# A change to a kernel

A Trainium2 kernel in raw Bass. Each change is traced through the code before it is run; then its result is given, and at the end why.

## The inputs

From the reference program:

~~~python
D_MODEL = 1024
BATCH = 1
SEQ = 512
DEPTH = 1
DEC_BATCH = 8
DEC_SEQ = 8
PAST_LEN = 1024
PAGE_SIZE = 128
HEAD_DIM = 64
N_HEADS = D_MODEL // (2 * HEAD_DIM)
N_KV_HEADS = N_HEADS // 2
KV_GROUP = N_HEADS // N_KV_HEADS
ATTN_WIDTH = N_HEADS * HEAD_DIM
KV_WIDTH = N_KV_HEADS * HEAD_DIM
N_IDX_HEADS = 8
IDX_DIM = 64
TOPK_MAX = 256
Q_BLOCK = 128
ROPE_THETA = 10000.0
POOL_WINDOWS = (2, 4, 8, 16)
N_POOL_GROUPS = len(POOL_WINDOWS)
POOL_WIDTH = D_MODEL // 2
POOL_GROUP = POOL_WIDTH // N_POOL_GROUPS
POOL_HIST = max(POOL_WINDOWS) - 1
N_GROUPS = 4
EXPERTS_PER_GROUP = 8
N_EXPERTS = N_GROUPS * EXPERTS_PER_GROUP
TOP_K = 2
D_EXPERT = D_MODEL // 2
MOE_BLOCK = 128
RMS_EPS = 1e-6
SEGMENTS = (ATTN_WIDTH, KV_WIDTH, KV_WIDTH, N_IDX_HEADS * IDX_DIM, IDX_DIM, N_IDX_HEADS,
            POOL_WIDTH, D_MODEL, D_MODEL)
PROJ_WIDTH = sum(SEGMENTS)
kernel_name = 'dsa_pool_gated_hmoe_step'
~~~

The reference program's inputs, by name, type and shape:

~~~text
x_prompt: float32 [1, 512, 1024]
x_sample: float32 [8, 8, 1024]
cache_k: float32 [1, 80, 128, 4, 64]
cache_v: float32 [1, 80, 128, 4, 64]
cache_idx_k: float32 [1, 80, 128, 64]
state_pool: float32 [1, 8, 15, 512]
page_table: int32 [8, 8]
attn_norm_g: float32 [1, 1024]
w_in: float32 [1, 1024, 4168]
w_pool: float32 [1, 4, 128, 128]
pool_scale: float32 [1, 512]
w_branch_attn: float32 [1, 512, 1024]
w_branch_pool: float32 [1, 512, 1024]
w_out: float32 [1, 1024, 1024]
ffn_norm_g: float32 [1, 1024]
w_router_group: float32 [1, 1024, 4]
b_router_group: float32 [1, 4]
w_router_expert: float32 [1, 1024, 32]
b_router_expert: float32 [1, 32]
w_exp_gate: float32 [1, 32, 1024, 512]
w_exp_up: float32 [1, 32, 1024, 512]
w_exp_down: float32 [1, 32, 512, 1024]
final_norm_g: float32 [1024]
~~~

## The kernel

This version passes the check below. Parts that the changes do not touch are left out, as marked.

~~~python
import numpy as np
from contextlib import ExitStack
import concourse.bass as bass
from concourse import mybir
F32 = mybir.dt.float32
BF16 = mybir.dt.bfloat16
I32 = mybir.dt.int32
ALU = mybir.AluOpType
ACT = mybir.ActivationFunctionType
AX = mybir.AxisListType.X
P = 128
D = 1024
KD = D // P
# ... lines 14 to 22 left out
TILES = 5
# ... lines 24 to 29 left out
UW = D // 2
EG, EPG = 4, 8
NE = EG * EPG
DE = D // 2
KE = DE // P
# ... lines 35 to 53 left out
def constants():
# ... lines 55 to 65 left out
    cur, prev, first, new, hist = [], [], [], [], []
    for w in WINDOWS:
# ... lines 68 to 70 left out
        first.append(inside / np.minimum(t_out + 1, w) - (t_in == t_out))
# ... lines 72 to 77 left out
    for name, m in (("bandcur", cur), ("bandprev", prev), ("bandfirst", first),
                    ("bandnew", new), ("bandhist", hist)):
        parts[name] = np.concatenate(m, axis=1)
    parts["newcausal"] = np.where(np.arange(DS)[None, :] <= t_in % DS, 0.0, -NEG)
# ... lines 82 to 87 left out
    parts["causal"] = np.where(t_out <= t_in, 0.0, -NEG)
# ... lines 89 to 92 left out
    parts["tri"] = (t_in < t_out) * 1.0
# ... lines 94 to 97 left out
    parts["rowx"] = np.where(parts["tok"] < NT, 2 * parts["tok"] - ABSENT, 0)
    parts["lift"] = ABSENT + t_in // CAP
    parts["half"] = t_in // CAP
# ... lines 101 to 105 left out
    where, at = {}, 0
    for name, a in parts.items():
        where[name] = (at, a.shape[1])
        at += a.shape[1]
    return where, np.concatenate([np.asarray(a, np.float32) for a in parts.values()], axis=1)
def program(nc, consts, where, x_prompt, x_sample, cache_k, cache_v, cache_idx_k, state_pool, page_table,
            attn_norm_g, w_in, w_pool, pool_scale, w_branch_attn, w_branch_pool, w_out, ffn_norm_g,
            w_router_group, b_router_group, w_router_expert, b_router_expert,
            w_exp_gate, w_exp_up, w_exp_down, final_norm_g,
# ... lines 115 to 132 left out
    with ctx:
        AW = 53200
        arena = ctx.enter_context(nc.sbuf_tensor("arena", [P, AW], F32))
        psum = ctx.enter_context(nc.psum_tensor("psum", [P, 8 * 512], F32))
        sems = {}
        def sem(name):
            sems[name] = ctx.enter_context(nc.semaphore(name))
            return sems[name]
        def at(off, *dims, rows=P):
            n = int(np.prod(dims))
            assert off + n <= AW, (off, dims)
            v = arena[0:rows, off:off + n]
            if len(dims) == 2:
                return v.rearrange("p (a b) -> p a b", b=dims[1])
            if len(dims) == 3:
                return v.rearrange("p (a b c) -> p a b c", b=dims[1], c=dims[2])
            return v
        def const(name, rows=P):
            o, n = where[name]
# ... lines 152 to 154 left out
        cst_w = sum(n for _, n in where.values())
# ... lines 156 to 161 left out
        assert cst_w <= XNT - 80
# ... lines 163 to 165 left out
        zrow = at(AW - 512, 512)
# ... lines 167 to 187 left out
        KIR = o
# ... lines 189 to 208 left out
        ZB = o
# ... lines 210 to 216 left out
        assert PR >= ZA and o <= ZB - 2 * NT
# ... lines 218 to 221 left out
        assert o <= ZB
        o = ZB
        xin = [at(ZB + i * D, D) for i in range(TILES)]
# ... lines 225 to 230 left out
        squares = at(o, D)
        diag = [at(o + D + s * P, P) for s in range(2)]
# ... lines 233 to 236 left out
        assert o <= AW - 512
        kb = at(ZB, 2, RP * 256)
        vb = at(ZB + 4096, 2, RP * 256)
        kTb = [at(ZB + 8192, 2, LS), kTb1]
        vnew = at(KIR, DB, 256, rows=DS)
        BANDS, GAR = where["bandcur"][0], KIR + 2048
        assert where["causal"][0] >= BANDS + 4 * NT and GAR + 4 * NT <= MP
        sgA = [at(BANDS + k * NT, NT) for k in range(4)] + [at(GAR + k * NT, NT) for k in range(4)]
        gb_raw = [at(ZB - 2 * NT + k * NT, NT) for k in range(2)] + [at(MP, NT)] + [at(QZ + k * NT, NT) for k in range(4)]
        assert NT <= 5 * P
        pgi = arena[0:DB, XNT - 80:XNT - 80 + NPAGE].bitcast(I32)
        pgw = at(SMALL + P, P, rows=DB)
        gidx = at(XNT - 72, 8).bitcast(I32)
        dT = attnT
        rmax, nmax, esum, rsum = (cols[:, 4 * j:4 * j + 4] for j in range(4))
        smax, snmax, ssum, srec = (cols[:, 25 + j:26 + j] for j in range(4))
        o = SMALL
        SG = o
        sgB = [at(o + k * NT, NT) for k in range(KD)]
# ... lines 256 to 267 stand in the diff
        ghot, gsh, gex = (at(o + j * TILES * EG, TILES, EG) for j in range(3)); o += 3 * TILES * EG
# ... lines 269 to 279 stand in the diff
        o = SG + 128
        xs2 = [at(o, D), at(W1 - D, D)]
        xn2 = [at(o + D + s * D, D) for s in range(2)]
        xn2T = [at(o + 3 * D + s * D, KD, P) for s in range(2)]
        wu2 = [at(BANDS, 4, DE), at(GAR, 4, DE)]
        o = SG
        trib = at(o, 64).bitcast(BF16); o += 64
        oneb = at(o, 64).bitcast(BF16); o += 64
        xg = [at(o + s * D, 512) for s in range(2)]; o += 2 * D
        xT = [at(o + s * 512, KD // 2, P) for s in range(2)]; o += 1024
        sg = [at(o + s * 512, DE // 2) for s in range(2)]; o += 1024
        hb = [at(o + s * 512, DE // 2) for s in range(2)]; o += 1024
        hT = [at(o + s * 256, KE // 2, P) for s in range(2)]; o += 512
        yo = [at(W1 - D + s * 512, 512) for s in range(2)]
        onehot = at(SG + 128 + 4 * D, TILES, 2, CAP)
        assert TILES * 2 * CAP <= D and 2 * CAP == P
        sidx2 = arena[:, o:o + 2].bitcast(I32); o += 2
        sidx = [sidx2[:, s:s + 1] for s in range(2)]
        syid = [arena[:, o + s:o + s + 1].bitcast(I32) for s in range(2)]; o += 2
        rowx, rowy = at(o, NE), at(o + NE, NE); o += 2 * NE
        oslot = arena[:, o:o + 1].bitcast(I32); o += 1
        orow = at(o, 1); o += 1
# ... lines 302 to 308 stand in the diff
        yg = [[at(W0 + (TILES * k + i) * D, D) for k in range(2)] for i in range(TILES)]
        yout = [at(W1 + i * D, D) for i in range(TILES)]
        xn2_d = nc.dram_tensor("xn2_d", (2 * NT, D // 2), F32, kind="Internal").ap()
        tab_d = nc.dram_tensor("tab_d", (SLOTS, 1), I32, kind="Internal").ap()
        y_d = nc.dram_tensor("y_d", (SLOTS, D), F32, kind="Internal").ap()
        y_halves = y_d.rearrange("r (h n) -> (r h) n", h=2)
        ident = const("ident")
        tab3 = {n: const(n).rearrange("p (t c) -> p t c", c=HALF) for n in ("cos", "nsin", "sin")}
# ... lines 317 to 320 left out
        S = {n: sem(n) for n in ("""
            const_in tab_in const2_in page_in pg_wide gain_in gain_t wqi_in hist_in wpool_in vnew_in late_in st_ready
            gi_ready sq_done rt_done dg_ready xt_done xn_ready
# ... lines 324 to 330 left out
            y_comb sq3 rt3 rs3 fin_ready y_out part_in sidx_set oh_ready tok_done tok_out sidx_in dvc plc passed y_zero""").split()}
        s_x = [sem(f"x_in{i}") for i in range(TILES)]
        s_y = [sem(f"y_rows_in{i}") for i in range(TILES)]
        s_res = sem("resid_in")
        s_ring = [sem(f"ring_in{s}") for s in range(2)]
        s_rs = [sem(f"roped_stored{s}") for s in range(2)]
        s_idx = sem("idxpage_in")
        s_kin = [sem(f"kpage_in{b}") for b in range(2)]
# ... lines 339 to 346 stand in the diff
        RING_LOADS += [("branch", mg) for mg in range(2)]
        w_out_v = w_out[0].rearrange("(k p) n -> p k n", p=P)
        RING_LOADS += [w_out_v[:, :, 0:512], w_out_v[:, :, 512:1024]]
        R_Q, R_KV, R_U, R_GATES, R_OUT = 0, 1, 2, 3, 9
        ring_total = [0, 0]
        RING_AT = []
        for n, what in enumerate(RING_LOADS):
            ring_total[n % 2] += 80 if isinstance(what, tuple) else 16
# ... lines 355 to 358 left out
        assert PRE <= 8 and EARLY <= 32 and EARLY - 16 <= 2 * len(gb_raw)
# ... lines 360 to 366 left out
        for n, (kind, _) in enumerate(JOBS):
# ... lines 368 to 378 left out
        def _(sp):
            c0 = where["lane"][0] + 1
# ... lines 381 to 384 left out
            c1 = where["bandcur"][0]
            sp.dma_start(arena[:, c0:c1], consts[:, c0:c1]).then_inc(S["tab_in"], 16)
            def load_ring(n):
# ... lines 388 to 390 left out
                if isinstance(what, tuple):
# ... lines 392 to 406 left out
            sp.dma_start(y_d[0:FIRST, :].rearrange("(p r) (h n) -> p (r h) n", p=P, h=2),
                         zrow.unsqueeze(1).to_broadcast([P, 2 * FIRST // P, 512])).then_inc(S["fill_out"], 16)
# ... lines 409 to 416 left out
                sp.dma_start(vnew[:, b, :], vnat[b * DS:(b + 1) * DS, PT_TILES, :]).then_inc(S["vnew_in"], 16)
            for n in range(4, 7):
                load_ring(n)
            sp.wait_ge(S["att_all"], 1)
            stores_done(sp)
            load_ring(7)
            sp.wait_ge(S["gs_done"], len(gb_raw))
            for i in range(TILES):
                sp.dma_start(resid[0:rows_of(i), i, :], x_rows[i]).then_inc(s_res, 16)
            with nc.allow_non_contiguous_dma(reason="router weights and rows for all partitions"):
                sp.dma_start(g2row, ffn_norm_g.to_broadcast([P, D])).then_inc(S["late_in"], 16)
                sp.dma_start(fgrow, final_norm_g.unsqueeze(0).to_broadcast([P, D])).then_inc(S["late_in"], 16)
                sp.dma_start(rbias[:, 0:EG], b_router_group.to_broadcast([P, EG])).then_inc(S["late_in"], 16)
                sp.dma_start(rbias[:, EG:], b_router_expert.to_broadcast([P, NE])).then_inc(S["late_in"], 16)
                sp.wait_ge(S["wr_zero"], 1)
                sp.dma_start(wr[:, :, 0:EG], w_router_group[0].rearrange("(k p) n -> p k n", p=P)).then_inc(S["late_in"], 16)
                sp.dma_start(wr[:, :, EG:EG + NE], w_router_expert[0].rearrange("(k p) n -> p k n", p=P)).then_inc(S["late_in"], 16)
            g_v = w_exp_gate[0].rearrange("e (p k) n -> e p (k n)", k=KD)
            u_v = w_exp_up[0].rearrange("e (p k) n -> e p (k n)", k=KD)
            d_v = w_exp_down[0].rearrange("e (q p t) n -> e p q (t n)", q=2, t=KE // 2)
            def flat(t):
# ... lines 438 to 502 stand in the diff
                sp.wait_ge(S["fin_ready"], i + 1)
                sp.dma_start(y_rows[i], yout[i][0:rows_of(i), :]).then_inc(S["y_out"], 16)
            sp.wait_ge(S["y_out"], 16 * TILES)
            sp.wait_ge(S["fill_out"], 32)
            stores_done(sp)
        @block.tensor
        def _(pe):
# ... lines 510 to 520 left out
            def project(i, w, n, late=None):
                r = rows_of(i)
                b = j_bank()
                for k in range(KD):
# ... lines 525 to 527 left out
                    if split_rows(i, n):
                        for half in range(2):
                            last = pe.matmul(bank(b, n // 2, slice(64 * half, 64 * half + 64)), lhs, w[:, k, n // 2 * half:n // 2 * half + n // 2],
# ... lines 531 to 536 left out
            def qi_product(i):
# ... lines 538 to 540 left out
                for k in range(KD):
                    lhs = xnT[:, k, i * P:i * P + r]
                    for half in range(2):
                        out = bank(b, QIH, slice(64 * half, 64 * half + 64)) if r == 64 else bank(b + half, QIH)
                        last = pe.matmul(out, lhs, wqi[:, k, QIH * half:QIH * half + QIH], start=(k == 0), stop=(k == KD - 1))
                last.then_inc(S["jp"], 1)
            def turn_x(i):
                r = rows_of(i)
                pe.wait_ge(S["dg_ready"], i + 1)
                for half in range(2):
                    g = 2 * i + half
                    if g >= 2:
                        pe.wait_ge(S["xn_ready"], g - 1)
                    for k in range(4):
                        kk = 4 * half + k
                        last = pe.matmul(bank(g % 2, r, at0=k * P), xin[i][0:r, kk * P:(kk + 1) * P], diag[i % 2][0:r, 0:r], start=True, stop=True)
                    last.then_inc(S["xt_done"], 1)
# ... lines 558 to 562 left out
            for i in range(PT_TILES):
                turn_x(i)
# ... lines 565 to 569 left out
            turn_x(PT_TILES)
# ... lines 571 to 579 left out
            def turn_keys(*tiles):
                pe.wait_ge(S["ki_roped"], tiles[-1] + 1)
                b = t_bank()
                for n, i in enumerate(tiles):
# ... lines 584 to 634 left out
            for bp in range(DB // 2):
# ... lines 636 to 650 left out
                for c, (b, n) in enumerate(((2, 512), (3, 512), (7, DS))):
# ... lines 652 to 655 left out
            for what, slot, first in (("q", R_Q, 4), ("k", R_KV, 9), ("u", R_U, 14)):
                ring_ready(slot)
                for i in range(TILES):
                    if what != "q" or i:
                        project(i, ring[slot % 2], 512)
                    if i == 0:
                        if what == "k":
                            turn(first - 1, 8, NS, NS)
                        elif what == "u":
                            turn(first - 1, 2, NS, P)
                    elif what != "u":
                        turn(first + i - 1, 4 if what == "q" else 2, rows_of(i - 1), P)
# ... lines 668 to 747 left out
            for bp in range(DB // 2):
# ... lines 749 to 762 left out
                for c, n in enumerate((512, 512, DS)):
# ... lines 764 to 816 left out
            for p3 in range(3):
# ... lines 818 to 820 left out
                for m in range((EARLY - 24) // 2 if p3 == 0 else 0, 4):
                    for hh in range(2):
# ... lines 823 to 828 left out
                            g_evac("gate_ev")
                        else:
                            for br, src in enumerate((attnT, poT)):
                                b = g_bank()
                                for k in range(4):
                                    last = pe.matmul(bank(b, HN), w[:, 4 * br + k, m * P:(m + 1) * P], src[:, k, tc], start=(k == 0), stop=(k == 3))
                                last.then_inc(S["g_done"], 1)
                                g_evac("br_ev")
            ring_ready(R_OUT)
            pe.wait_ge(S["m_done"], KD * 2)
            pe.wait_ge(S["late_in"], 96)
            def out_proj(i, half):
                if i >= 2 and half == 0:
                    pe.wait_ge(S["h_add"], i - 1)
                if i == PT_TILES:
                    for k in range(4 * half, 4 * half + 4):
                        for c in range(2):
                            last = pe.matmul(bank(4, 512, slice(64 * c, 64 * c + 64)), sgA[k][:, SEQ:NT], ring[(R_OUT + c) % 2][:, k, :],
                                             start=(k == 0), stop=(k == KD - 1))
                else:
                    for k in range(KD):
                        last = pe.matmul(bank(4 + 2 * (i % 2) + half), sgA[k][:, i * P:(i + 1) * P], ring[(R_OUT + half) % 2][:, k, :],
                                         start=(k == 0), stop=(k == KD - 1))
                if half:
                    last.then_inc(S["h_done"], 1)
            def turn_2(i):
                r = rows_of(i)
                pe.wait_ge(S["h_add"], i + 1)
                for half in range(2):
                    g = 2 * i + half
                    if g >= 2:
                        pe.wait_ge(S["x2e"], g - 1)
                    for k in range(4):
                        kk = 4 * half + k
                        last = pe.transpose(bank(g % 2, r, at0=k * P), resid[0:r, i, kk * P:(kk + 1) * P], ident[0:r, 0:r])
                    last.then_inc(S["x2t"], 1)
            def route(i):
# ... lines 866 to 869 left out
                for k in range(KD):
                    last = pe.matmul(bank(2 + i % 2, P, slice(0, r)), xn2T[i % 2][:, k, 0:r], wr[:, k, :], start=(k == 0), stop=(k == KD - 1))
# ... lines 872 to 899 left out
            for i in range(TILES):
                for k in range(2):
                    for half in range(2):
                        last = pe.matmul(bank(5, NE, slice(CAP * half, CAP * half + CAP)), onehot[:, i, k, :], t32[5 * k][:, i, :],
                                         start=(i == 0 and k == 0), stop=(i == TILES - 1 and k == 1))
            last.then_inc(S["tok_done"], 1)
            def turn_x(m, s, n):
                pe.wait_ge(m["xg_in"], 16 * (n + 1))
                pe.sem_inc(S["passed"], 1)
# ... lines 909 to 929 stand in the diff
                pe.sem_inc(S["passed"], 1)
# ... lines 931 to 975 stand in the diff
                        turn_x(OV, 0, n)
                        gate_up(OV, 0, n)
                        turn_h(OV, 0, n)
                        down(OV, 0, n)
            with pe.Else():
                pe.nop()
        @block.scalar
        def _(act):
# ... lines 984 to 997 left out
            for i in range(TILES):
# ... lines 999 to 1002 left out
                act.activation(rt1[:, i:i + 1], ss1[:, i:i + 1], ACT.Sqrt, bias=eps, scale=1.0 / D).then_inc(S["rt_done"], 1)
# ... lines 1004 to 1172 left out
            for i in range(TILES):
# ... lines 1174 to 1179 left out
                act.activation(rt2[0:r, i:i + 1], ss2[0:r, i:i + 1], ACT.Sqrt, bias=eps[0:r], scale=1.0 / D).then_inc(S["rt2"], 1)
                act.wait_ge(S["rs2"], i + 1)
                act.activation(xs2[i % 2][0:r, :], resid[0:r, i, :], ACT.Copy, scale=rstd2[0:r, i:i + 1]).then_inc(S["xs2_r"], 1)
            for n, (src, dst) in enumerate(((gsh, gex), (vdf, vex))):
                act.wait_ge(S["gexp_in"], n + 1)
                act.activation(dst, src, ACT.Exp).then_inc(S["gexp_out"], 1)
            def take_x(m, s, n):
                act.wait_ge(m["xt_done"], n + 1)
                act.copy(xT[s].rearrange("p k t -> p (k t)"), bank(0)).then_inc(m["xt_ev"], 1)
            def silu(m, s, n):
                act.wait_ge(m["gu_done"], n + 1)
                act.activation(sg[s], bank(2 + s, DE // 2), ACT.Silu).then_inc(m["silu"], 1)
            def take_h(m, s, n):
                act.wait_ge(m["ht_done"], n + 1)
                act.copy(hT[s].rearrange("p k t -> p (k t)"), bank(1, KE * CAP)).then_inc(m["ht_ev"], 1)
            def expert_pair(i, last_pair=False):
                for s in range(2):
                    silu(M[s], s, i)
                    if not (last_pair and s == 1):
                        take_x(M[1 - s], 1 - s, i + s)
                    take_h(M[s], s, i)
            take_x(M[0], 0, 0)
            expert_pair(0)
            with act.Fori(1, NE // 2 - 1) as i:
                expert_pair(i)
            expert_pair(NE // 2 - 1, True)
            act.wait_ge(M[1]["y_done"], NE // 2)
# ... lines 1207 to 1210 left out
            with act.If(over > CAP):
                with act.Fori(0, NE) as e:
                    with act.Fori(0, NB) as b:
                        n = e * NB + b + N0
                        take_x(OV, 0, n)
                        silu(OV, 0, n)
                        take_h(OV, 0, n)
# ... lines 1218 to 1220 left out
            for i in range(TILES):
# ... lines 1222 to 1226 left out
                act.activation(psum[0:r, b:b + D], resid[0:r, i, :], ACT.Square, accum_out=ss3[0:r, i:i + 1]).then_inc(S["sq3"], 1)
                act.wait_ge(S["sq3"], i + 1)
                act.activation(rt3[0:r, i:i + 1], ss3[0:r, i:i + 1], ACT.Sqrt, bias=eps[0:r], scale=1.0 / D).then_inc(S["rt3"], 1)
        @block.vector
        def _(dve):
# ... lines 1232 to 1242 left out
            dve.tensor_copy(pgw.rearrange("b (j g) -> b j g", g=GR), pgi.unsqueeze(2).to_broadcast([DB, NPAGE, GR])).then_inc(S["pg_wide"], 1)
            dve.wait_ge(S["gain_t"], 2)
            dve.tensor_scalar(gidx, bank(3, DB), float(GR), const("lane"), ALU.mult, ALU.add).then_inc(S["gi_ready"], 1)
            def scaled_ident(i):
                dve.wait_ge(S["rt_done"], i + 1)
                link(dve.reciprocal(rstd1[:, i:i + 1], rt1[:, i:i + 1]))
                if i >= 2:
                    dve.wait_ge(S["xt_done"], 2 * (i - 1))
# ... lines 1251 to 1253 left out
            for g in range(2 * TILES):
                i, half = g // 2, g % 2
                r = rows_of(i)
                dve.wait_ge(S["xt_done"], g + 1)
                dve.tensor_tensor(xnT[:, 4 * half:4 * half + 4, i * P:i * P + r], bank(g % 2).rearrange("p (k t) -> p k t", t=P)[:, :, 0:r],
                                  gain1[:, 4 * half:4 * half + 4].unsqueeze(2).to_broadcast([P, 4, r]), ALU.mult).then_inc(S["xn_ready"], 1)
                if half and i + 2 < TILES:
# ... lines 1261 to 1276 left out
            dve.tensor_tensor(wl, dmask, bank(6, NS).unsqueeze(1).to_broadcast([P, DB // 2, NS]), ALU.mult).then_inc(S["wl_ready"], 1)
# ... lines 1278 to 1302 left out
            link(dve.tensor_tensor(sc_s[:, PAST:LS], sc_s[:, PAST:LS], const("newcausal", NS), ALU.add))
# ... lines 1304 to 1377 left out
            dve.memset(lg, 0.0)
            def add_residual(i):
# ... lines 1380 to 1382 left out
                if i == PT_TILES:
                    dve.tensor_tensor(resid[0:r, i, 0:512], bank(4, 512, slice(0, r)), resid[0:r, i, 0:512], ALU.add)
                    dve.tensor_tensor(resid[0:r, i, 512:D], bank(4, 512, slice(r, 2 * r)), resid[0:r, i, 512:D], ALU.add).then_inc(S["h_add"], 1)
                else:
                    dve.tensor_tensor(resid[0:r, i, :], psum[0:r, b:b + D], resid[0:r, i, :], ALU.add).then_inc(S["h_add"], 1)
            def take_turned(i):
                r = rows_of(i)
                for half in range(2):
                    g = 2 * i + half
# ... lines 1392 to 1394 left out
                    dve.tensor_tensor(xn2T[i % 2][:, 4 * half:4 * half + 4, 0:r], bank(g % 2).rearrange("p (k t) -> p k t", t=P)[:, :, 0:r],
                                      gain2[:, 4 * half:4 * half + 4].unsqueeze(2).to_broadcast([P, 4, r]), ALU.mult).then_inc(S["x2e"], 1)
                dve.wait_ge(S["rt2"], i + 1)
                dve.reciprocal(rstd2[0:r, i:i + 1], rt2[0:r, i:i + 1]).then_inc(S["rs2"], 1)
            def take_logits(i):
                r = rows_of(i)
                dve.wait_ge(S["rs2"], i + 1)
                dve.wait_ge(S["r_done"], i + 1)
                dve.scalar_tensor_tensor(lg[0:r, i, :], bank(2 + i % 2, EG + NE, slice(0, r)), rstd2[0:r, i:i + 1], rbias[0:r, :],
                                         ALU.mult, ALU.add).then_inc(S["r_add"], 1)
            dve.tensor_tensor(signed, const("valid").unsqueeze(2).to_broadcast([P, TILES, NE]),
                              const("sign").unsqueeze(1).to_broadcast([P, TILES, NE]), ALU.mult)
            dve.tensor_copy(lastb, const("last"))
            dve.tensor_copy(trib, const("tri"))
            dve.memset(oneb, 1.0).then_inc(S["tri_ready"], 1)
            dve.tensor_copy(toki, const("tok")).then_inc(S["tri_ready"], 1)
            dve.wait_ge(s_res, 16 * TILES)
            dve.wait_ge(S["late_in"], 96)
            add_residual(0)
            add_residual(1)
            for i in range(2, TILES):
                take_turned(i - 2)
                take_logits(i - 2)
                if i == TILES - 1:
                    take_turned(i - 1)
                add_residual(i)
            take_logits(TILES - 2)
            take_turned(TILES - 1)
# ... lines 1423 to 1425 left out
            def first_of(v, n, top, hot, a, b):
                def over(x):
                    return x.unsqueeze(2).to_broadcast([P, TILES, n])
                link(dve.tensor_reduce(top, v, AX, ALU.max))
                link(dve.tensor_tensor(a, v, over(top), ALU.is_equal))
                link(dve.scalar_tensor_tensor(b, a, -64.0, iota[:, 0:n].unsqueeze(1).to_broadcast([P, TILES, n]), ALU.mult, ALU.add))
                link(dve.tensor_reduce(least, b, AX, ALU.min))
                link(dve.tensor_tensor(hot, b, over(least), ALU.is_equal))
            gl, el = lg[:, :, 0:EG], lg[:, :, EG:]
            first_of(gl, EG, gmax, ghot, t32[0][:, :, 0:EG], t32[1][:, :, 0:EG])
            dve.tensor_tensor(gsh, gl, gmax.unsqueeze(2).to_broadcast([P, TILES, EG]), ALU.subtract).then_inc(S["gexp_in"], 1)
            link(dve.tensor_scalar(ghot, ghot, NEG, -NEG, ALU.mult, ALU.add))
            link(dve.tensor_tensor(t32[2].rearrange("p t (g e) -> p t g e", e=EPG), el.rearrange("p t (g e) -> p t g e", e=EPG),
                                   ghot.unsqueeze(3).to_broadcast([P, TILES, EG, EPG]), ALU.add))
# ... lines 1440 to 1444 left out
            dve.tensor_tensor(ab, t32[0], signed, ALU.mult).then_inc(S["a_ready"], 1)
            over_e = [P, TILES, NE]
            dve.wait_ge(S["a_ready"], 1)
            dve.tensor_tensor(t32[0], t32[3], const("rowx").unsqueeze(2).to_broadcast(over_e), ALU.mult)
            dve.tensor_tensor(t32[5], t32[4], const("rowx").unsqueeze(2).to_broadcast(over_e), ALU.mult)
# ... lines 1450 to 1455 left out
            for k, r in enumerate((r1, r2)):
                ins = dve.tensor_tensor(onehot[:, :, k, :], iota[:, 0:CAP].unsqueeze(1).to_broadcast([P, TILES, CAP]),
                                        r.unsqueeze(2).to_broadcast([P, TILES, CAP]), ALU.is_equal)
            ins.then_inc(S["oh_ready"], 1)
            dve.wait_ge(S["oh_ready"], 1)
            for hot, r, sl in ((t32[3], r1, s1), (t32[4], r2, s2)):
                dve.tensor_tensor(t32[1], hot, const("base").unsqueeze(1).to_broadcast(over_e), ALU.mult)
                link(dve.tensor_tensor(t32[2], hot, const("jump").unsqueeze(1).to_broadcast(over_e), ALU.mult))
# ... lines 1464 to 1491 left out
            for w, first, second in ((w_lo, top1, top2), (w_hi, top2, top1)):
                link(dve.tensor_tensor(gw, w1, first, ALU.mult))
# ... lines 1494 to 1498 left out
            def expert_h(m, s, n):
                dve.wait_ge(m["silu"], n + 1)
                dve.tensor_tensor(hb[s], sg[s], bank(2 + s, DE // 2, at0=DE // 2), ALU.mult).then_inc(m["h_ready"], 1)
            def expert(m, s, n, stored=None):
                expert_h(m, s, n)
                dve.wait_ge(m["y_done"], n + 1)
                if stored is not None:
                    dve.wait_ge(m["y_st"], stored)
                dve.tensor_copy(yo[s], bank(4 + s)).then_inc(m["y_ev"], 1)
# ... lines 1508 to 1510 left out
            for s in range(2):
                expert(M[s], s, 0)
            with dve.Fori(1, NE // 2 - 1) as i:
                for s in range(2):
                    expert(M[s], s, i, 16 * i)
            expert(M[0], 0, NE // 2 - 1, 16 * (NE // 2 - 1))
# ... lines 1517 to 1523 left out
            with dve.If(over > CAP):
                with dve.Fori(N0, N0 + NE * NB) as n:
                    expert(OV, 0, n, 32 * n - 16 * N0)
                dve.wait_ge(S["sc_st"], 16 * 3 * TILES)
                for i in range(TILES):
                    last = add_rows(i, 0, w_late)
                link(last)
            with dve.Else():
                dve.nop()
            def final(i):
                r = rows_of(i)
                dve.wait_ge(S["rt3"], i + 1)
                dve.reciprocal(rstd3[0:r, i:i + 1], rt3[0:r, i:i + 1]).then_inc(S["rs3"], 1)
                dve.wait_ge(S["rs3"], i + 1)
                dve.scalar_tensor_tensor(yout[i][0:r, :], resid[0:r, i, :], rstd3[0:r, i:i + 1], fgrow[0:r, :], ALU.mult, ALU.mult).then_inc(S["fin_ready"], 1)
            for i in range(TILES):
                dve.wait_ge(s_y[i], 32)
                add_rows(i, 1, w_hi).then_inc(S["y_comb"], 1)
                if i:
                    final(i - 1)
            final(TILES - 1)
        @block.gpsimd
        def _(pool):
# ... lines 1547 to 1551 left out
            def gather(out, src, index, done):
                pool.indirect_dma_start(out, None, src, bass.IndirectOffsetOnAxis(ap=index, axis=0)).then_inc(done, 16)
            def gather_x(s, done):
                pool.indirect_dma_start(xg[s], None, xn2_d, bass.IndirectOffsetOnAxis(ap=sidx[s], axis=0),
                                        bounds_check=2 * NT - 1, oob_is_err=False).then_inc(done, 16)
            def scatter_y(s, done):
                pool.indirect_dma_start(y_halves, bass.IndirectOffsetOnAxis(ap=syid[s], axis=0), yo[s], None,
# ... lines 1559 to 1564 left out
            def rotate(src, i, heads):
# ... lines 1566 to 1570 left out
                def t(name):
                    return tab3[name][0:r, i, :].unsqueeze(1).to_broadcast(full)
                for half in range(2):
                    pool.tensor_tensor(a[:, :, half, :], x[:, :, half, :], t("cos"), ALU.mult)
# ... lines 1575 to 1593 left out
            for job, (kind, i) in enumerate(JOBS):
# ... lines 1595 to 1645 left out
                    pool.wait_ge(S["mask_s"], 1)
                    pool.wait_ge(S["te"], T0)
                else:
                    pool.wait_ge(S["sl_done"], bp)
                for b2 in range(2):
                    c = SEQ + (2 * bp + b2) * DS
                    last = pool.tensor_copy(kTb[b2][:, :, PAST:LS], kT[:, :, c:c + DS])
                last.then_inc(S["knew_ev"], 1)
            pool.wait_ge(S["att_all"], 1)
            stores_done(pool)
            pool.memset(wr, 0.0).then_inc(S["wr_zero"], 1)
            pool.wait_ge(S["late_in"], 96)
            for i in range(TILES):
                r = rows_of(i)
                pool.wait_ge(S["xs2_r"], i + 1)
                if i >= 2:
                    pool.wait_ge(s_xst[i % 2], 16 * (i // 2))
                pool.tensor_tensor(xn2[i % 2][0:r, :].rearrange("r (h p t) -> r p h t", h=2, t=4),
                                   xs2[i % 2][0:r, :].rearrange("r (p h t) -> r p h t", h=2, t=4),
                                   g2row[0:r, :].rearrange("r (p h t) -> r p h t", h=2, t=4), ALU.mult).then_inc(S["xn2_r"], 1)
                pool.wait_ge(S["xn2_r"], i + 1)
                pool.dma_start(xn2_d[2 * i * P:2 * (i * P + r), :].rearrange("(n h) d -> n (h d)", h=2), xn2[i % 2][0:r, :]).then_inc(s_xst[i % 2], 16)
            pool.wait_ge(s_xst[0], 48)
# ... lines 1669 to 1673 left out
            for e in range(2):
                gather_x(e, M[e]["xg_in"])
            pool.wait_ge(S["tok_out"], 2)
            with pool.Fori(1, NE // 2) as i:
                for s in range(2):
                    pool.wait_ge(M[s]["xt_done"], i)
                    pool.tensor_copy(sidx[s], rowx[:, bass.ds(2 * i + s, 1)]).then_inc(S["sidx_set"], 1)
                    pool.wait_ge(S["sidx_set"], 4 * i + 2 * s - 3)
                    pool.sem_inc(S["passed"], 1)
                    gather_x(s, M[s]["xg_in"])
                    pool.wait_ge(M[s]["y_ev"], i)
                    pool.sem_inc(S["passed"], 1)
                    pool.tensor_copy(syid[s], rowy[:, bass.ds(2 * i + s - 2, 1)]).then_inc(S["sidx_set"], 1)
# ... lines 1687 to 1702 left out
            for i in range(TILES):
                r = rows_of(i)
                pool.indirect_dma_start(yg[i][0][0:r, :], None, y_d[0:FIRST - CAP, :], bass.IndirectOffsetOnAxis(ap=dest[0:r, 0, i:i + 1], axis=0),
# ... lines 1706 to 1715 left out
            with pool.If(over > CAP):
                for s in range(2):
                    pool.wait_ge(M[s]["y_st"], 16 * (NE // 2))
                    pool.wait_ge(M[s]["y_done"], NE // 2)
                pool.wait_ge(S["zero_st"], 16)
                pool.wait_ge(S["tri_ready"], 2)
                for i in range(TILES):
                    r = rows_of(i)
                    for k in range(2):
                        pool.indirect_dma_start(tab_d, bass.IndirectOffsetOnAxis(ap=dest[0:r, k, i:i + 1], axis=0),
# ... lines 1726 to 1733 left out
                with pool.Fori(0, NE) as e:
                    with pool.Fori(0, NB) as b:
                        n = e * NB + b
                        pool.wait_ge(OV["xt_done"], n + N0)
                        for half in range(2):
                            pool.dma_start(oslot[CAP * half:CAP * half + CAP, :], tab_d[bass.ds(n * CAP + FIRST, CAP), :]).then_inc(S["sidx_in"], 16)
# ... lines 1740 to 1744 left out
                        pool.tensor_scalar(sidx[0], orow, const("half"), None, ALU.add).then_inc(S["sidx_set"], 1)
                        pool.wait_ge(S["sidx_set"], 2 * NE + 2 * n)
                        pool.sem_inc(S["passed"], 1)
                        gather_x(0, OV["xg_in"])
                        pool.wait_ge(OV["y_ev"], n + N0 + 1)
                        pool.sem_inc(S["passed"], 1)
                        rows = y_d[bass.ds(n * CAP + FIRST, CAP), :]
                        for half in range(2):
                            pool.dma_start(rows[:, 512 * half:512 * half + 512], yo[0][64 * half:64 * half + 64, :]).then_inc(OV["y_st"], 16)
                pool.wait_ge(OV["y_st"], 32 * (N0 + NE * NB) - 16 * N0)
# ... lines 1755 to 1760 left out
INS = ("x_prompt", "x_sample", "cache_k", "cache_v", "cache_idx_k", "state_pool", "page_table", "attn_norm_g",
       "w_in", "w_pool", "pool_scale", "w_branch_attn", "w_branch_pool", "w_out", "ffn_norm_g", "w_router_group",
       "b_router_group", "w_router_expert", "b_router_expert", "w_exp_gate", "w_exp_up", "w_exp_down", "final_norm_g")
OUTS = ((1, SEQ, D), (DB, DS, D), (1, 1, SEQ, NKV, HD), (1, 1, SEQ, NKV, HD), (1, 1, SEQ, HD), (1, 1, HIST, UW),
        (1, DB, DS, NKV, HD), (1, DB, DS, NKV, HD), (1, DB, DS, HD), (1, DB, HIST, UW))
def kernel(**inputs):
# ... lines 1767 to 1769 left out
    where, consts = constants()
# ... lines 1771 to 1774 left out
    outs = [nc.dram_tensor(f"out_{i}", s, F32, kind="ExternalOutput").ap() for i, s in enumerate(OUTS)]
    program(nc, ins[0], where, *ins[1:], *outs)
    r = run_bass_kernel_spmd(nc, [arrays], core_ids=[0])
    return tuple(r.results[0][f"out_{i}"] for i in range(len(OUTS)))
~~~

## The check

Each version is built for the chip and then run in the instruction-level simulator with its race detector on. The run must end, and the outputs must be finite and agree with the reference within bounds. A version can fail by a data race, a semaphore race, a deadlock, NaN or inf, wrong values, a read of memory that it has not written, or a refusal by the build. The simulator fills memory that was never written with NaN and refuses most reads of bytes that still belong to an earlier tile.

## Change 1, to the kernel above

~~~diff
--- before.py
+++ after.py
@@ -256,12 +256,12 @@
         assert SG + KD * NT <= GAR
         o = GAR + 4 * NT
         W0 = max(o, SG + 7000); o = W0 + 12288
+        W2D = o
+        g2row, wr = at(W2D + D, D), at(W2D + 2 * D, KD, P); o += 4 * D
+        assert W2D + 2 * D >= ZB and KD * P == D
         resid = at(o, TILES, D); o += TILES * D
-        g2row = at(o, D); o += D
-        fgrow = at(o, D); o += D
-        wr = at(o, KD, P); o += KD * P
-        rbias = at(o, EG + NE); o += EG + NE
-        lg = at(o, TILES, EG + NE); o += TILES * (EG + NE)
+        fgrow = at(where["newcausal"][0], D)
+        assert where["newcausal"][0] >= BANDS + 4 * DE and where["newcausal"][0] + D <= where["tri"][0]
         RT = o
         t32 = [at(o + j * 160, TILES, NE) for j in range(6)]; o += 960
         gmax, least, top1, top2, vdf, vex, gw, s1, s2, w1, w2, w_lo, w_hi, r1, r2, w_early, w_late = (at(o + j * TILES, TILES) for j in range(17)); o += 17 * TILES
@@ -269,11 +269,15 @@
         ab = at(o, 80).bitcast(BF16).rearrange("p (t e) -> p t e", e=NE); o += 80
         dest = arena[:, o:o + 2 * TILES].bitcast(I32).rearrange("p (k t) -> p k t", t=TILES); o += 2 * TILES
         toki = arena[:, o:o + TILES].bitcast(I32); o += TILES
-        signed = at(o, TILES, NE); o += TILES * NE
         lastb = at(o, NE // 2).bitcast(BF16); o += NE // 2
         pmax = at(o, TILES); o += TILES
         flag = arena[:, o:o + 1].bitcast(I32); o += 1
-        assert o <= AW, o
+        assert o <= AW - 512, o
+        o = SG + 128 + 5 * D
+        rbias = at(o, EG + NE); o += EG + NE
+        lg = at(o, TILES, EG + NE); o += TILES * (EG + NE)
+        signed = at(o, TILES, NE); o += TILES * NE
+        assert o <= SG + 128 + 5 * D + 512
         W1 = SMALL - 12288
         assert W1 - D >= XNT + 4096 and SG + 128 + 5 * D <= GAR
         wg2 = at(XNT, KD, DE)
@@ -302,7 +306,7 @@
         assert o <= GAR
         wg = [at(b, KD, DE) for b in (W0, W1)]
         wu = [at(b + 4096, KD, DE) for b in (W0, W1)]
-        wd = [at(b + 8192, KE, D) for b in (W0, W1)]
+        wd = [at(b, KE, D) for b in (W0 + 8192, W1 + 8192, W2D)]
         wgu = [at(b, 2, KD * DE) for b in (W0, W1)]
         zeros = at(W1, 8 * D)
         YZ = (SLOTS - FIRST) // (8 * P)
@@ -339,8 +343,11 @@
         s_vin = [sem(f"vpage_in{b}") for b in range(2)]
         s_xst = [sem(f"xn2_stored{s}") for s in range(2)]
         M = [{n: sem(f"{n}{s}") for n in
-              ("wg_in wu_in wd_in xg_in xt_done xt_ev gu_done silu h_ready "
+              ("xg_in xt_done xt_ev gu_done silu h_ready "
                "ht_done ht_ev y_done y_ev y_st").split()} for s in range(2)]
+        s_gu = [sem(f"gate_up_in{j}") for j in range(3)]
+        s_wd = [sem(f"down_in{j}") for j in range(3)]
+        GU_STEP = (32, 32, 48)
         OV, N0 = M[0], NE // 2
         RING_LOADS = [w_in_v[:, :, c:c + 512] for c in (C_Q, C_K, C_U)]
         RING_LOADS += [w_in_v[:, :, c + 512 * mg:c + 512 * mg + 512] for c in (C_GA, C_GB) for mg in range(2)]
@@ -438,65 +445,63 @@
                 return t.rearrange("p k n -> p (k n)")
             def by_half(t):
                 return t.rearrange("p (q t) n -> p q (t n)", q=2)
-            def load_expert(i, s, first=False, gate=True, up=True):
-                e = 2 * i + s
-                m = M[s]
-                if up and not first:
-                    sp.wait_ge(m["gu_done"], i)
-                if gate:
-                    sp.dma_start(flat(wg[s]), g_v[bass.ds(e, 1), :, :].squeeze(0)).then_inc(m["wg_in"], 16)
-                if up:
-                    sp.dma_start(flat(wu[s]), u_v[bass.ds(e, 1), :, :].squeeze(0)).then_inc(m["wu_in"], 16)
-                if not first:
-                    sp.wait_ge(m["y_done"], i)
-                sp.dma_start(by_half(wd[s]), d_v[bass.ds(e, 1), :, :].squeeze(0)).then_inc(m["wd_in"], 16)
-            load_expert(0, 0, first=True)
+            def load_gate_up(e, j):
+                gate, up = g_v[bass.ds(e, 1), :, :].squeeze(0), u_v[bass.ds(e, 1), :, :].squeeze(0)
+                if j == 2:
+                    sp.dma_start(flat(wg2), gate).then_inc(s_gu[j], 16)
+                    for h in range(2):
+                        sp.dma_start(flat(wu2[h]), up[:, 4 * DE * h:4 * DE * (h + 1)]).then_inc(s_gu[j], 16)
+                else:
+                    sp.dma_start(flat(wg[j]), gate).then_inc(s_gu[j], 16)
+                    sp.dma_start(flat(wu[j]), up).then_inc(s_gu[j], 16)
+            def load_down(e, j):
+                sp.dma_start(by_half(wd[j]), d_v[bass.ds(e, 1), :, :].squeeze(0)).then_inc(s_wd[j], 16)
+            def load_six(i, skip=0):
+                for c in range(skip, 6):
+                    used = M[(c - 3) % 2]
+                    sp.wait_ge(used["gu_done"], 3 * i + (c - 3) // 2 + 1)
+                    load_gate_up(6 * i + c, c % 3)
+                    sp.wait_ge(used["y_done"], 3 * i + (c - 3) // 2 + 1)
+                    load_down(6 * i + c, c % 3)
+            load_gate_up(0, 0)
+            load_down(0, 0)
             load_ring(8)
-            sp.wait_ge(M[0]["wg_in"], 16)
-            sp.dma_start(flat(wg2), g_v[2]).then_inc(M[0]["wg_in"], 16)
+            sp.dma_start(flat(wg2), g_v[2]).then_inc(s_gu[2], 16)
             load_ring(9)
             load_ring(10)
-            sp.dma_start(flat(wg[1]), g_v[1]).then_inc(M[1]["wg_in"], 16)
+            sp.dma_start(flat(wg[1]), g_v[1]).then_inc(s_gu[1], 16)
             sp.wait_ge(S["h_done"], TILES)
-            sp.dma_start(flat(wu[1]), u_v[1]).then_inc(M[1]["wu_in"], 16)
+            sp.dma_start(flat(wu[1]), u_v[1]).then_inc(s_gu[1], 16)
+            load_down(1, 1)
             sp.wait_ge(s_xst[0], 48)
             sp.wait_ge(s_xst[1], 32)
-            sp.dma_start(by_half(wd[1]), d_v[1]).then_inc(M[1]["wd_in"], 16)
+            sp.dma_start(flat(wu2[0]), u_v[2, :, 0:4 * DE]).then_inc(s_gu[2], 16)
             sp.wait_ge(M[1]["xg_in"], 16)
-            sp.dma_start(flat(wu2[0]), u_v[2, :, 0:4 * DE]).then_inc(S["part_in"], 16)
-            sp.dma_start(flat(wu2[1]), u_v[2, :, 4 * DE:]).then_inc(M[0]["wu_in"], 16)
-            sp.wait_ge(M[0]["gu_done"], 1)
-            sp.wait_ge(M[0]["wg_in"], 32)
-            sp.dma_start(flat(wg[0]), g_v[4]).then_inc(M[0]["wg_in"], 16)
-            load_expert(1, 0, gate=False, up=False)
-            sp.wait_ge(M[0]["wu_in"], 32)
-            sp.dma_start(flat(wu[0]), u_v[4]).then_inc(M[0]["wu_in"], 16)
-            load_expert(1, 1)
-            load_expert(2, 0, gate=False, up=False)
-            load_expert(2, 1)
-            with sp.Fori(3, NE // 2 - 1) as i:
-                for s in range(2):
-                    load_expert(i, s)
+            sp.dma_start(flat(wu2[1]), u_v[2, :, 4 * DE:]).then_inc(s_gu[2], 16)
+            load_down(2, 2)
+            load_six(0, skip=3)
+            with sp.Fori(1, 5) as i:
+                load_six(i)
             for s in range(2):
-                m = M[s]
-                sp.wait_ge(m["gu_done"], NE // 2 - 1)
+                m = M[1 - s]
+                n = (NE - 5 + s) // 2 + 1
+                sp.wait_ge(m["gu_done"], n)
                 if s:
-                    sp.wait_ge(S["part_in"], 48)
-                for half, names in enumerate((("part_in", "part_in"), ("wg_in", "wu_in"))):
+                    sp.wait_ge(S["part_in"], 32)
+                for half in range(2):
                     ks = slice(4 * half, 4 * half + 4)
-                    for w, v, name in zip((wg[s], wu[s]), (g_v, u_v), names):
-                        sp.dma_start(flat(w[:, ks, :]), v[NE - 2 + s, :, 4 * half * DE:4 * (half + 1) * DE]).then_inc((m if half else S)[name], 16)
-                sp.wait_ge(m["y_done"], NE // 2 - 1)
-                sp.dma_start(by_half(wd[s]), d_v[NE - 2 + s]).then_inc(m["wd_in"], 16)
+                    for w, v in ((wg[s], g_v), (wu[s], u_v)):
+                        sp.dma_start(flat(w[:, ks, :]), v[NE - 2 + s, :, 4 * half * DE:4 * (half + 1) * DE]).then_inc(s_gu[s] if half else S["part_in"], 16)
+                sp.wait_ge(m["y_done"], n)
+                load_down(NE - 2 + s, s)
             sp.wait_ge(S["flag_ready"], 1)
             over = sp.value_load(flag[0:1, 0:1], min_val=0, max_val=NT)
             with sp.If(over > CAP):
                 sp.wait_ge(S["y_comb"], TILES)
                 with sp.Fori(0, NE) as e:
                     sp.wait_ge(OV["y_done"], e * NB + N0)
-                    sp.dma_start(flat(wg[0]), g_v[bass.ds(e, 1), :, :].squeeze(0)).then_inc(OV["wg_in"], 16)
-                    sp.dma_start(flat(wu[0]), u_v[bass.ds(e, 1), :, :].squeeze(0)).then_inc(OV["wu_in"], 16)
-                    sp.dma_start(by_half(wd[0]), d_v[bass.ds(e, 1), :, :].squeeze(0)).then_inc(OV["wd_in"], 16)
+                    load_gate_up(e, 0)
+                    load_down(e, 0)
             with sp.Else():
                 sp.nop()
             for i in range(TILES):
@@ -909,21 +914,20 @@
                 for t in range(KD // 2):
                     last = pe.transpose(bank(0, P, at0=t * P), xg[s][:, t:KD // 2 * (P - 1) + t + 1:KD // 2], ident)
                 last.then_inc(m["xt_done"], 1)
-            def gate_up(m, s, n, third=False, halves=False):
+            def gate_up(m, s, n, j=0, halves=None):
                 pe.wait_ge(m["xt_ev"], n + 1)
                 for k in range(KD):
                     if halves and k == 4:
-                        pe.wait_ge(m["wg_in"], 16 * (n + 1))
-                        pe.wait_ge(m["wu_in"], 16 * (n + 1))
+                        pe.wait_ge(s_gu[j], halves)
                     x_k = xT[s][:, k % 4, CAP * (k // 4):CAP * (k // 4) + CAP]
                     for q in range(2):
                         rows, cut = slice(CAP * q, CAP * q + CAP), slice(256 * q, 256 * q + 256)
-                        if third:
+                        if j == 2:
                             pe.matmul(bank(2 + s, 256, rows), x_k, wg2[:, k, cut], start=(k == 0), stop=(k == KD - 1), skip_group_check=True)
                             last = pe.matmul(bank(2 + s, 256, rows, 256), x_k, wu2[k // 4][:, k % 4, cut], start=False, stop=(k == KD - 1), skip_group_check=True)
                         else:
                             last = pe.matmul(bank(2 + s, 512, rows).rearrange("p (w n) -> p w n", w=2), x_k,
-                                             wgu[s][:, :, DE * k + 256 * q:DE * k + 256 * q + 256], start=(k == 0), stop=(k == KD - 1))
+                                             wgu[j][:, :, DE * k + 256 * q:DE * k + 256 * q + 256], start=(k == 0), stop=(k == KD - 1))
                 last.then_inc(m["gu_done"], 1)
             def turn_h(m, s, n):
                 pe.wait_ge(m["h_ready"], n + 1)
@@ -931,45 +935,43 @@
                 for t in range(KE // 2):
                     last = pe.transpose(bank(1, P, at0=t * P), hb[s][:, t:KE // 2 * (P - 1) + t + 1:KE // 2], ident)
                 last.then_inc(m["ht_done"], 1)
-            def down(m, s, n):
+            def down(m, s, n, j=0):
                 pe.wait_ge(m["ht_ev"], n + 1)
                 for k in range(KE):
                     for half in range(2):
                         last = pe.matmul(bank(4 + s, 512, slice(64 * half, 64 * half + 64)), hT[s][:, k % 2, CAP * (k // 2):CAP * (k // 2) + CAP],
-                                         wd[s][:, k, 512 * half:512 * half + 512],
+                                         wd[j][:, k, 512 * half:512 * half + 512],
                                          start=(k == 0), stop=(k == KE - 1))
                 last.then_inc(m["y_done"], 1)
-            def expert_pair(i, last_pair=False):
-                for s in range(2):
-                    m = M[s]
-                    halves = last_pair
-                    if halves:
-                        pe.wait_ge(S["part_in"], 48 + 32 * s)
-                    else:
-                        pe.wait_ge(m["wg_in"], 16 * (i + 1))
-                        pe.wait_ge(m["wu_in"], 16 * (i + 1))
-                    third = isinstance(i, int) and 2 * i + s == 2
-                    if third:
-                        pe.wait_ge(S["part_in"], 16)
-                    gate_up(m, s, i, third, halves)
-                    if not (last_pair and s == 1):
-                        turn_x(M[1 - s], 1 - s, i + s)
-                    turn_h(m, s, i)
-                    pe.wait_ge(m["wd_in"], 16 * (i + 1))
-                    down(m, s, i)
+            def expert(i, c, last=False):
+                s, j = c % 2, c % 3
+                m, n, use = M[s], 3 * i + c // 2, 2 * i + c // 3 + 1
+                if last:
+                    pe.wait_ge(S["part_in"], 32 + 32 * s)
+                    gate_up(m, s, n, j, GU_STEP[j] * use)
+                else:
+                    pe.wait_ge(s_gu[j], GU_STEP[j] * use)
+                    gate_up(m, s, n, j)
+                if not (last and s):
+                    turn_x(M[1 - s], 1 - s, n + s)
+                turn_h(m, s, n)
+                pe.wait_ge(s_wd[j], 16 * use)
+                down(m, s, n, j)
             turn_x(M[0], 0, 0)
             pe.wait_ge(S["flag_ready"], 1)
-            expert_pair(0)
-            expert_pair(1)
-            with pe.Fori(2, NE // 2 - 1) as i:
-                expert_pair(i)
-            expert_pair(NE // 2 - 1, True)
+            for c in range(6):
+                expert(0, c)
+            with pe.Fori(1, 5) as i:
+                for c in range(6):
+                    expert(i, c)
+            for c in range(2):
+                expert(5, c, last=True)
             pe.wait_ge(S["flag_ready"], 1)
             over = pe.value_load(flag[0:1, 0:1], min_val=0, max_val=NT)
             with pe.If(over > CAP):
                 with pe.Fori(0, NE) as e:
-                    for w in ("wg_in", "wu_in", "wd_in"):
-                        pe.wait_ge(OV[w], 16 * (e + N0 + 1))
+                    pe.wait_ge(s_gu[0], 32 * (e + 12))
+                    pe.wait_ge(s_wd[0], 16 * (e + 12))
                     pe.sem_inc(S["passed"], 1)
                     with pe.Fori(0, NB) as b:
                         n = e * NB + b + N0
~~~

### Trace

1. The hunks, in order.
 - Layout: `W2D = o` opens a third down slot. `g2row` and `wr` move inside it and `resid` follows it. `fgrow` moves to `where["newcausal"][0]` in the constants.
 - Tail: `rbias`, `lg` and `signed` move to `SG + 128 + 5 * D`. The limit falls to `AW - 512`.
 - `wd` gets three entries.
 - Semaphores: `wg_in/wu_in/wd_in` go. `s_gu[3]`, `s_wd[3]` and `GU_STEP = (32, 32, 48)` arrive.
 - Sync queue: `load_gate_up`, `load_down`, `load_six`, a reordered start, new last loads and new overflow loads.
 - Tensor queue: `gate_up` and `down` take slot `j`. `expert(i, c)` runs six per trip, and the overflow waits change.

2. Does slot reuse wait for the right expert? Expert e = 6i+c uses slot c%3, whose last user is e-3.
 - i=0, c=3: the wait is on M[0] at 0+0+1 = 1, which is expert 0.
 - c=4: M[1] at 1, expert 1. c=5: M[0] at 2, expert 2.
 - i=1, c=0: M[(-3)%2] = M[1], and 3 + (-2) + 1 = 2. Expert 3 is M[1], n=1, so count 2 is right.
 - i=4, c=5: M[0] at 12+1+1 = 14. Expert 26 is n=13, so it matches.
 The same numbers serve `y_done` before `wd` is overwritten.

3. Last two loads. At s=0, expert 30 goes to slot 0, last used by 27 (M[1], n=13), so count 14 is needed; `n = (32-5)//2+1` = 14. At s=1, expert 31 goes to slot 1, last used by 28 (M[0], n=14), so count 15 is needed; 28//2+1 = 15. Both agree.

4. Gate and up counts. Slot 2's first use is `wg2`, `wu2[0]`, `wu2[1]` = 48, and `expert(0,2)` waits for 48·1. A middle trip is i=2, c=4: slot 1, use 4+1+1 = 6 for expert 16. Slot 1 holds 1, 4, 7, 10, 13, 16, the sixth. For expert 30 the use is 11. Ten full uses give 320 and the second halves add 32, so 352 = 32·11. Expert 31 gives 352 as well.

5. Could increments from two uses meet one wait? The load for e is issued only after `gu_done` of e-3, and the tensor queue waited for e-3's full count before that. For `part_in`, SP waits 32 before the loads at s=1, and the tensor side waits 32 and then 64. Each `s_gu` wait needs all increments issued by then, and SP's wait for 32 puts the later `part_in` increments behind the first 32. The DMA completion rule in the Trainium skill, that only the full count proves landing, is respected.

6. Down counts. Each slot gets 16 per use, and `expert` waits `16 * use`. Expert 31 has use 11, and slot 1 receives 11 loads. In overflow, slot 0 has had 11 uses, so e=0 waits 32·12 and 16·12, one more load. Its writer waits `OV["y_done"] >= N0` at e=0, which covers all of M[0]. Slots 1 and 2 are not used there.

7. Is there a wait cycle? Expert 3's load needs only expert 0 done, and the tensor queue reaches expert 3 after 0, 1 and 2, whose loads are all issued before `load_six`. The loop covers 3 to 29, and 30 and 31 follow. Turning x for n+s keeps the old sequence: c=1 gives M[0], n+1. With c=5 the next is 3i+3, the next trip's c=0. No cycle appears.

8. `wd[2]` covers W2D to W2D+4D, over `g2row` and `wr`. `load_down(2, 2)` follows waits on both `s_xst` counts, which follow the Pool reads of `g2row`, and on `M[1]["xg_in"]`. That gather takes indices derived from routing, so every `wr` matmul precedes it. Closed.

9. When are `g2row` and `wr` written? `g2row` may start below ZB, under `gb_raw[0:2]` at ZB-1152. Its DMA follows `sp.wait_ge(S["gs_done"], len(gb_raw))`, the count named for those buffers. `wr` lies at or above ZB by the assertion, and its memset waits `att_all` and the stores.

10. `rbias`, `lg` and `signed` take 40+200+160 = 400 words at SG+5248. `sgB` ends at SG+4608, so it is clear. `hT` starts at SG+128+2048+1024+1024+1024 = SG+5248, the same words. The first `hT` write follows expert 0's gate product, after `pe.wait_ge(S["flag_ready"], 1)`. The printed reads of `lg` and `signed` belong to routing, ahead of the experts. `onehot` ends at SG+5248, so it does not touch them. Earlier owners near KIR are attention buffers, and the exact offset is unprinted.

11. `wd[1]` is now loaded after `h_done` instead of after the `xn2` stores. It spans SMALL-4096 to SMALL. `xs2[1]` ends at W1 and the other routing buffers start at SG = SMALL, so the two removed waits guard nothing printed there. `wu2[0]` at BANDS+0..2048 lies over `sgA`, whose last read is covered by `h_done`.

12. `fgrow`: does it meet `sgA[3]`? `sgA[0:4]` runs to BANDS+4·576 = BANDS+2304, and its contents live until `out_proj`. The `fgrow` DMA is issued before that. The new assertion only gives BANDS+2048. Everything hangs on the widths of the five band blocks. Three are most likely 4·128 = 512 each. If `bandnew` and `bandhist` are 4·64 wide, `newcausal` starts at 2048 and 256 words of `sgA[3]` are hit. If they are 4·128 wide, it starts at 2560 and is clear. The lines that build them are left out, so no collision is shown.

13. `fgrow` also covers constants up to `tri`, `causal` among them. Its load follows `att_all`. The late constants with printed positions (`tok` users, `tri`, `rowx`, `half`) come at or after `tri` or are unprinted.

14. Space: old moved items total 5120+3·1024+40+200+160 = 8592 words, and the new ones 4096+5120 = 9216. That is 624 words more, with 512 words less allowed. The starting offset is unprinted, so the total cannot be formed. The tail now avoids `zrow`.

15. Operands: `wgu[j]` is indexed only for j 0 and 1, and j=2 takes the `wg2/wu2` branch with `start=False` on the second matmul, as before. OV calls use j=0. `halves=352` is truthy. Legal.

16. Weighing: slot, count and wait arithmetic all hold. The riskiest new access is the `fgrow` load beside `sgA[3]`; the line `where["newcausal"][0] >= BANDS + 4 * DE` closes it for `wu2[0]` only. Should the narrow widths hold, a data race would come first. The printed lines do not establish it, so the forecast is a pass with clear doubt.

Verdict before the run: it passes the check (chance of passing: 60 in 100).

### Result

The version failed with a data race.

~~~text
RaceCondition: Single-core race (core 0)
WRITE(arena) without proper synchronization with prior op WRITE(arena) which is Activation instruction #261, but this WRITE is only synchronized with Activation instructions through #257. The current op is SDMA packets on HWDGE queue of SP (qSPDynamicHW) engines 0,1,2,3,4,5,6,7,8,9,10,11,12,13,14,15 (#39 on engine 0).
Prior Instruction I-3528 : ACT Activation out=[dt.float32@arena_set+2337:[[53200, 128], [1, 576]]] in=[dt.float32@arena_set+2337:[[53200, 128], [1, 576]], 0, 1, 0] func=ActivationFunctionType.Sigmoid  update:S[gs_done]++1
Current Instruction I-110 :  SP DMACopy out=[dt.float32@arena_set+2657:[[53200, 128], [1, 1024]]] in=[dt.float32@in_final_norm_g_set:[[0, 128], [1, 1024]]] queue=qSPDynamicHW mode=Copy oob_is_err=True cce_op=AluOpType.bypass single_packet=False ant_dge_precooked=True  update:S[late_in]+=16
~~~

## Trying a fix

Step 12's narrow case: 2657 is `fgrow`, also `newcausal`; 2337 is `sgA[3]`, 576 words to 2913, so 256 overlap. The wait for seven `gs_done` misses the Sigmoid write. Loading `fgrow` after `h_done` frees `sgA`; the `late_in` waits before it must then drop to 80.

~~~diff
--- before.py
+++ after.py
@@ -433,5 +433,4 @@
             with nc.allow_non_contiguous_dma(reason="router weights and rows for all partitions"):
                 sp.dma_start(g2row, ffn_norm_g.to_broadcast([P, D])).then_inc(S["late_in"], 16)
-                sp.dma_start(fgrow, final_norm_g.unsqueeze(0).to_broadcast([P, D])).then_inc(S["late_in"], 16)
                 sp.dma_start(rbias[:, 0:EG], b_router_group.to_broadcast([P, EG])).then_inc(S["late_in"], 16)
                 sp.dma_start(rbias[:, EG:], b_router_expert.to_broadcast([P, NE])).then_inc(S["late_in"], 16)
@@ -472,4 +471,6 @@
             sp.dma_start(flat(wg[1]), g_v[1]).then_inc(s_gu[1], 16)
             sp.wait_ge(S["h_done"], TILES)
+            with nc.allow_non_contiguous_dma(reason="final gain row for all partitions"):
+                sp.dma_start(fgrow, final_norm_g.unsqueeze(0).to_broadcast([P, D])).then_inc(S["late_in"], 16)
             sp.dma_start(flat(wu[1]), u_v[1]).then_inc(s_gu[1], 16)
             load_down(1, 1)
@@ -842,5 +843,5 @@
             ring_ready(R_OUT)
             pe.wait_ge(S["m_done"], KD * 2)
-            pe.wait_ge(S["late_in"], 96)
+            pe.wait_ge(S["late_in"], 80)
             def out_proj(i, half):
                 if i >= 2 and half == 0:
@@ -1412,5 +1413,5 @@
             dve.tensor_copy(toki, const("tok")).then_inc(S["tri_ready"], 1)
             dve.wait_ge(s_res, 16 * TILES)
-            dve.wait_ge(S["late_in"], 96)
+            dve.wait_ge(S["late_in"], 80)
             add_residual(0)
             add_residual(1)
@@ -1533,4 +1534,5 @@
             with dve.Else():
                 dve.nop()
+            dve.wait_ge(S["late_in"], 96)
             def final(i):
                 r = rows_of(i)
@@ -1657,5 +1659,5 @@
             stores_done(pool)
             pool.memset(wr, 0.0).then_inc(S["wr_zero"], 1)
-            pool.wait_ge(S["late_in"], 96)
+            pool.wait_ge(S["late_in"], 80)
             for i in range(TILES):
                 r = rows_of(i)
~~~

`h_done` follows every `out_proj` read of `sgA`, which closes the overlap. Five early loads give 80, and the sixth is ordered after them through the tensor queue's wait, so no early wait races with it. Only `final` needs 96. Remaining risks are a left-out wait for 96, a late-read constant below `tri`, and another fault of the change hidden so far; a pass is more likely than not. Chance of passing: 72 in 100.

The patched version passed the check.

The run confirms that a load behind `h_done` clears the race and that counts of 80 and 96 work; the patched version was not run on a chip. The patch cures the fault and gives up the overlap of this load with the gates. "the `late_in` waits before it must then drop to 80" holds for tensor and vector, without which `h_done` cannot complete; nothing before `h_done` needs Pool's wait lowered. The forecast's doubts rested on left-out lines.

## Why change 1 failed

The message reports that the `fgrow` write is not ordered after the Sigmoid's write to the same bytes. The rule behind it is that a later write must be ordered after the earlier one, and a wait for seven increments orders SP only after the Activation work that those increments cover. Before change 1, `fgrow` followed `g2row` in the tail, away from `sgA`, so its early issue needed no order against the writes of `sgA`.

A chip would be harmed (not run). `sgA[3]` must live until `out_proj`, and `fgrow` until `final`. Tensor waited for all of `late_in` before `out_proj`, so both were written by then, and whichever write landed last spoiled the other.

The trace in hindsight. Step 12 found the exact pair and the exact 256 words, then dropped them because "no collision is shown". It never counted the semaphore: seven `gs_done` increments cannot cover eight `sgA` gates plus the raw ones.

Printed lines favoured the narrow layout. The old assertion protects `sgA` with `where["causal"][0] >= BANDS + 4 * NT`, naming `causal` and not the earlier `newcausal`. The new one demands only `BANDS + 4 * DE`, which is 2048 against the 2304 that `sgA[0:4]` needs. Nothing else printed kept `fgrow` off `sgA[3]`.

Step 16 saw that the assertion closes the question for `wu2[0]` only, yet forecast a pass. Step 13 tested `fgrow` only against constants and `att_all`, which does not order it after the gates.

Step 10 has a slip: `onehot` holds 5·2·64 = 640 words and ends at SG+4864; SG+5248 is only the end of its allotted space. Steps 10 and 14 also miscount the moved items: `EG + NE` is 36, so `rbias`, `lg` and `signed` take 36 + 180 + 160 = 376 words, not 400, and the old total in step 14 is 8568, which makes the growth 648 words. The conclusions of both steps stand.

To carry over. When a buffer moves onto reused space but its load stays where it was, compare its range with every owner still live at that point, and count the semaphore wait against the last write and last read of each. An assertion that covers one owner (here `wu2[0]`) says nothing of a longer one (`sgA`).
